# A change to a kernel

A Trainium2 kernel in raw Bass. Each change is traced through the code before it is run; then its result is given, and at the end why.

## The inputs

From the reference program:

~~~python
D_MODEL = 1024
BATCH = 1
SEQ = 512
DEPTH = 1
CHUNK = 64
EPS = 1e-6
A_HEADS = 8
A_KV_HEADS = 2
A_HEAD_DIM = 64
A_GROUP = A_HEADS // A_KV_HEADS
A_WINDOW = 128
A_WINDOW_CHUNKS = A_WINDOW // CHUNK
REL_BUCKETS = 32
REL_MAX_DIST = 128
B_HEADS = 4
B_KEY_DIM = 128
B_VAL_DIM = 128
B_CONV = 4
B_CONV_CH = 2 * B_HEADS * B_KEY_DIM + B_HEADS * B_VAL_DIM
MEM_LEN = 256
X_HEADS = 4
X_HEAD_DIM = 128
N_GROUPS = 4
EXPERTS_PER_GROUP = 8
N_EXPERTS = N_GROUPS * EXPERTS_PER_GROUP
TOP_K_IN_GROUP = 2
D_EXPERT = 256
IN_SIZES = (A_HEADS * A_HEAD_DIM, A_KV_HEADS * A_HEAD_DIM, A_KV_HEADS * A_HEAD_DIM,
            B_HEADS * B_KEY_DIM, B_HEADS * B_KEY_DIM, B_HEADS * B_VAL_DIM, B_HEADS * B_VAL_DIM,
            B_HEADS, B_HEADS, D_MODEL, D_MODEL)
IN_COLS = sum(IN_SIZES)
kernel_name = "hybrid_swa_gdn_hmoe_block"
~~~

The reference program's inputs, by name, type and shape:

~~~text
x: float32 [1, 512, 1024]
mem: float32 [1, 256, 1024]
rel_bias_table: float32 [32, 8]
norm_mix_g: float32 [1, 1024]
w_in: float32 [1, 1024, 4872]
a_sink: float32 [1, 8]
b_conv_w: float32 [1, 4, 1536]
b_A_log: float32 [1, 4]
b_dt_bias: float32 [1, 4]
b_norm_g: float32 [1, 128]
w_up_a: float32 [1, 512, 1024]
w_up_b: float32 [1, 512, 1024]
w_out: float32 [1, 1024, 1024]
norm_x_g: float32 [1, 1024]
norm_mem_g: float32 [1, 1024]
w_cq: float32 [1, 1024, 512]
w_ck: float32 [1, 1024, 512]
w_cv: float32 [1, 1024, 512]
w_co: float32 [1, 512, 1024]
norm_ffn_g: float32 [1, 1024]
w_group_router: float32 [1, 1024, 4]
b_group_router: float32 [1, 4]
w_expert_router: float32 [1, 1024, 32]
b_expert_router: float32 [1, 32]
w_exp_gate: float32 [1, 32, 1024, 256]
w_exp_up: float32 [1, 32, 1024, 256]
w_exp_down: float32 [1, 32, 256, 1024]
norm_final_g: float32 [1024]
~~~

## The kernel

This version passes the check below. Parts that the changes do not touch are left out, as marked.

~~~python
from contextlib import ExitStack
import numpy as np
import concourse.bass as bass
from concourse import mybir
F32 = mybir.dt.float32
F32R = mybir.dt.float32r
I32 = mybir.dt.int32
ALU = mybir.AluOpType
ACT = mybir.ActivationFunctionType
AX = mybir.AxisListType.X
P = 128
T = 512
NT = T // P
D = 1024
KD = D // P
EPS = 1e-6
A_HEADS, A_DIM, WIN = 8, 64, 64
A_KEYS = 3 * WIN
BIAS_W = 192
B_HEADS = 4
X_HEADS = 4
MEM = 256
NM = MEM // P
BUCKETS = 32
EXPERTS, GROUPS, PER_GROUP, FE = 32, 4, 8, 256
CAP = 64
# ... lines 27 to 44 left out
C_AQ, C_AK, C_BQ, C_BZ, C_AB, C_GA, C_GB = 0, 512, 768, 2304, 2816, 2824, 3848
# ... lines 46 to 85 left out
def job_order():
    jobs = [("vec",)] + [("hT", "mix", t, q) for t in range(NT) for q in range(2)]
# ... lines 88 to 113 left out
    for t in range(NT):
        other += [[("sc", t, 0), ("sc", t, 2)], [("sc", t, 1), ("sc", t, 3)]] + [[g] for g in gates[2 * t:2 * t + 2]]
        other += [[("pt", t, g)] for g in range(4 if t else 2)] + [[("pv", t)]]
    n = 0
    for k, job in enumerate(delta):
        jobs.append(job)
        while n < len(other) and n * len(delta) < (k + AHEAD) * len(other):
            jobs += other[n]
            n += 1
# ... lines 123 to 142 stand in the diff
ON_ACT = {"o2", "tAT", "w", "u", "ty", "ga", "gb", "pt", "pv", "aq", "ak", "av", "ck", "cq", "xs", "xp"}
def split(job):
    return job[0] in ("conv", "z", "ak", "ua", "ub", "wo", "cq", "co") or (job[0] == "gb" and job[1] >= 2)
def emptied_by(job):
    return "act" if job[0] in ON_ACT or job[:2] == ("hT", "ffn") else "dve"
def chunks_of(job):
    k = job[0]
    if k == "conv":
        return [("w_in", C_BQ + 256 * (job[1] // 2))]
    if k == "z":
        return [("w_in", C_BZ + 256 * job[1])]
# ... lines 154 to 174 left out
def program(nc, x, mem, rel_bias_table, norm_mix_g, w_in, a_sink, b_conv_w, b_A_log, b_dt_bias, b_norm_g,
# ... lines 176 to 178 left out
    jobs = job_order()
    at = {job: n for n, job in enumerate(jobs)}
    nth = {}
# ... lines 182 to 193 stand in the diff
    for job in jobs:
        for c in chunks_of(job):
# ... lines 196 to 200 left out
    for job in jobs:
        for c in chunks_of(job):
            first_use.setdefault(c, job)
# ... lines 204 to 210 stand in the diff
    h_rows = nc.dram_tensor("h_rows", (T, D), F32, kind="Internal").ap()
    slot_dest = nc.dram_tensor("slot_dest", (SLOTS, 1), I32, kind="Internal").ap()
    y_half = nc.dram_tensor("y_half", (2 * 2 * T, D // 2), F32, kind="Internal").ap()
    with ExitStack() as ctx:
        def sb(name, shape, dt=F32):
            return ctx.enter_context(nc.sbuf_tensor(name, shape, dt))
        def sem(name):
            return ctx.enter_context(nc.semaphore(name))
        bank = ctx.enter_context(nc.psum_tensor("bank", [P, BANKS, 512], F32))
        xres = sb("xres", [P, NT, D])
        hT = sb("hT", [P, KD, T])
        mT = hT
        rows = sb("rows", [P, 2, D])
# ... lines 224 to 226 left out
        TINY = 960
        tiny = sb("tiny", [P, TINY])
        rt = sb("rt", [P, 1280])
        arena_words = 32768
        with nc.sbuf_tensor("arena", [P, arena_words], F32) as arena:
            pass
# ... lines 233 to 240 stand in the diff
                assert top[0] <= limit, top[0]
                return a.rearrange(pattern, **kw) if pattern else a
            return cut
        cut = cutter(arena, arena_words)
        qkv = cut(12 * T, "p (i t) -> p i t", i=12)
        gate_a = cut(8 * T, "p (i t) -> p i t", i=8)
# ... lines 247 to 252 left out
        av = cut(NT * P, "p (i t) -> p i t", i=NT)
        bias = rows[:, :, :].rearrange("p t d -> p (t d)")[:, 0:A_HEADS * A_KEYS].rearrange("p (h k) -> p h k", h=A_HEADS)
# ... lines 255 to 262 left out
        state = cut(T, "p (h l) -> p h l", h=B_HEADS)
        o_sb = cut(2 * T, "p (b h l) -> p b h l", b=2, h=B_HEADS)
# ... lines 265 to 267 left out
        memT = arena[:, 10240:12288].rearrange("p (k m) -> p k m", k=KD)
        cqT = arena[:, 12288:14336].rearrange("p (h t) -> p h t", h=X_HEADS)
# ... lines 270 to 278 stand in the diff
        xgT = cut(2 * KD * CAP, "p (b k s) -> p b k s", b=2, k=KD)
        gated = rt[:, 0:P]
        hid = gated
        gate_th = gated
        hidT = rt[:, P:2 * P]
        ysb = rows[:, :, :].rearrange("p t (b n) -> p (t b) n", n=512)[:, 0:DEEP]
        cut = cutter(tiny, TINY)
        cols = cut(4 * KD + 48)
        gcol = {k: cols[:, KD * n:KD * n + KD] for n, k in enumerate(("mix", "x", "mem"))}
        gcol["ffn"] = cols[:, 3 * KD + 48:4 * KD + 48]
        sink = cut(A_HEADS)
        a_log, dt_b = cut(B_HEADS), cut(B_HEADS)
        gain_b = cut(P)
# ... lines 292 to 300 stand in the diff
        w_rt = cut(KD * 36, "p (k c) -> p k c", k=KD)
        b_grp, b_exp = cut(GROUPS), cut(EXPERTS)
        slot_iota, dest_id, half_id = cut(CAP), cut(2 * NT), cut(1)
# ... lines 304 to 308 left out
        top_e, sel_e = cut(NT * 8, "p (t n) -> p t n", t=NT), cut(2 * NT, "p (t j) -> p t j", t=NT)
        oh = [cut(128, "p (t e) -> p t e", t=NT) for _ in range(3)]
        before = cut(160, "p (t e) -> p t e", t=NT + 1)
# ... lines 312 to 318 left out
        cut = cutter(cst, K_COLS, K_M1T * P)
        at_slot = [cut(NT * CAP, "p (t s) -> p t s", t=NT) for _ in range(2)]
        dest_of = [cut(NT * EXPERTS, "p (t e) -> p t e", t=NT) for _ in range(2)]
# ... lines 322 to 328 left out
        ident = const(K_ID)
        def over_heads(m):
            return m.rearrange("p (o l) -> p o l", o=1).to_broadcast([P, B_HEADS, P])
        def per_head(s, c, n=P):
            return s[:, 4 * c:4 * c + 4].rearrange("p (h o) -> p h o", o=1).to_broadcast([P, B_HEADS, n])
# ... lines 334 to 341 left out
        h_hi_ready = {k: sem("h_hi_" + k) for k in ("mix", "gb", "x", "y", "m", "ox")}
        h_lo_ready = {k: sem("h_lo_" + k) for k in ("mix", "gb", "x", "y", "m")}
# ... lines 344 to 346 left out
        squared = sem("squared")
        rstd_ready = sem("rstd_ready")
        rows_ready = sem("rows_ready")
        hrow_ready = sem("hrow_ready")
        hrow_out = [sem("hrow_out0"), sem("hrow_out1")]
# ... lines 352 to 369 left out
        xmax_ready, xprob_ready = sem("xmax_ready"), sem("xprob_ready")
        merged_ready = sem("merged_ready")
        res_ready = sem("res_ready")
        grp_ready, grp_exp = sem("grp_ready"), sem("grp_exp")
# ... lines 374 to 380 stand in the diff
        turned, turned_sb = sem("turned"), sem("turned_sb")
        gu_done, gth_ready, hid_ready = sem("gu_done"), sem("gth_ready"), sem("hid_ready")
# ... lines 383 to 392 left out
        step = {k: sem("step_" + k) for k in ("act", "dve", "pool")}
        def steps(eng, own):
            counted = {}
            def count(s):
# ... lines 397 to 401 left out
            def after(ins, s=own):
                ins.then_inc(s, 1)
                eng.wait_ge(s, count(s))
# ... lines 405 to 408 left out
        def job_done(eng, job):
            eng.wait_ge(done, at[job] + 1)
        def job_empty(eng, job):
            eng.wait_ge(emptied[emptied_by(job)], nth[job])
# ... lines 413 to 429 left out
        def zs_of(job):
            _, n, tp = job
# ... lines 432 to 489 left out
        def _(sp):
            for t in range(NT):
                sp.dma_start(xres[:, t, :], x[0, t * P:(t + 1) * P, :]).then_inc(x_in[t], 16)
            def load_part(b, i):
                sp.dma_start(expert_parts(b)[i], expert_sources(b)[i]).then_inc(w_loaded[b], 16)
            for n, c in enumerate(chunks):
                if n >= RING:
                    chunk_free(sp, chunks[n - RING])
                if n == 0:
                    lead_dst, lead_src = chunk(c).rearrange("p (k c) -> p k c", k=KD), w_in[0, :, c[1]:c[1] + 256].rearrange("(k p) c -> p k c", p=P)
                    sp.dma_start(lead_dst[:, 0:4], lead_src[:, 0:4]).then_inc(lead_in, 16)
                for lo in (0, HALF):
# ... lines 502 to 504 left out
                    sp.dma_start(dst, src).then_inc(chunk_in[n % RING], 16)
                if n == RING - 1:
                    for dst, src in small:
                        sp.dma_start(dst, src).then_inc(small_in, 16)
                if n == RING + 1:
                    for dst, src in late:
                        sp.dma_start(dst, src).then_inc(late_in, 16)
                if n == place[("w_in", C_GB)] + 1:
                    job_empty(sp, ("sc", NT - 1, 3))
                    sp.dma_start(rows[:, :, :], mem[0].rearrange("(t p) d -> p t d", p=P)).then_inc(mem_in, 16)
                if n == place[("wo", 768)]:
                    sp.wait_ge(merged_ready, KD)
# ... lines 517 to 523 stand in the diff
            load_part(3, 0)
            load_part(3, 2)
            chunk_free(sp, chunks[-1])
            for i in range(3):
                load_part(UNROLL - 1, i)
            job_done(sp, ("xs", NT - 1, 1))
# ... lines 530 to 537 left out
            sp.dma_start(gain_out, norm_final_g.rearrange("(o d) -> o d", o=1).to_broadcast([P, D])).then_inc(gains_in, 16)
            def load_expert(i, b):
                parts, sources = expert_parts(b), expert_sources(i * UNROLL + b)
                sp.wait_ge(w_loaded[(b - 2) % UNROLL], i * 48 + (48 if b >= 2 else 0))
                sp.sem_inc(loading, 1)
                sp.wait_ge(gu_done, i * UNROLL + (b + 1 - UNROLL))
                for n in range(2):
                    sp.dma_start(parts[n], sources[n]).then_inc(w_loaded[b], 16)
                sp.wait_ge(down_done, i * UNROLL + (b + 1 - UNROLL))
                sp.dma_start(parts[2], sources[2]).then_inc(w_loaded[b], 16)
# ... lines 548 to 553 left out
            with sp.If(most > CAP):
                sp.wait_ge(down_done, EXPERTS)
                sp.wait_ge(listed, 16 * 2 * NT)
                for r, e, n in rounds(sp):
                    sp.wait_ge(more_down, n + 1)
                    for lo in (0, CAP):
                        sp.dma_start(y_all[lo:lo + CAP, :], slot_dest.rearrange("(s e) o -> s (e o)", e=EXPERTS)[bass.ds(r * CAP, CAP), :]).then_inc(more_idx_in, 16)
                    for part, src in zip(expert_parts(UNROLL - 1), expert_sources(e)):
                        sp.dma_start(part, src).then_inc(more_w, 16)
                sp.wait_ge(more_out, 16 * MORE)
            for b in range(DEEP):
                sp.wait_ge(y_out[b], y_total(b))
            y_of_tile = y_half.rearrange("(j t p h) c -> t p j (h c)", j=2, t=NT, h=2)
            for t in range(NT):
                for j in range(2):
                    sp.dma_start(arena[:, (2 * t + j) * D:(2 * t + j + 1) * D], y_of_tile[t, :, j, :]).then_inc(y_in[t], 16)
            for t in range(NT):
                sp.wait_ge(*((early_fin, t + 1) if t < 2 else (fin_ready, t - 1)))
                sp.dma_start(out[0, t * P:(t + 1) * P, :], xres[:, t, :]).then_inc(out_done, 16)
            sp.wait_ge(out_done, 16 * NT)
        @block.gpsimd
# ... lines 575 to 580 stand in the diff
                pool.wait_ge(chunk_in[place[c] % RING], 32 * (place[c] // RING + 1))
                pool.wait_ge(w_hi, m + 1)
# ... lines 583 to 595 left out
            for job in jobs:
# ... lines 597 to 599 left out
                if job == ("z", 0, 0):
                    pool.wait_ge(squared, NT)
# ... lines 602 to 630 left out
                if k == "G":
                    b = c % 2
                    pool.wait_ge(dec_exp, c + 1)
                    if c >= 2:
                        job_done(pool, ("tAT", c - 2))
                    after(pool.tensor_tensor(work["a"][:, b], work["e"][:, b], over_heads(const(K_STRICT)), ALU.mult), dec_ready)
                    after(pool.tensor_tensor(work["e"][:, b], work["e"][:, b], over_heads(const(K_INCL)), ALU.mult), dec_ready)
                if k == "tAT":
                    b = c % 2
                    pool.wait_ge(a_ready, c + 1)
# ... lines 641 to 655 stand in the diff
            last_row, last_half = pool.to_reg(T - 1), pool.to_reg(2 * 2 * T - 1)
            def column(table, rows_of, i, b):
# ... lines 658 to 695 left out
            with pool.If(most > CAP):
# ... lines 697 to 701 left out
                for r, e, n in rounds(pool):
# ... lines 703 to 706 left out
                    pool.tensor_scalar(y_idx[0], y_idx[1], 2.0, half_id, ALU.mult, ALU.add).then_inc(more_idx, 1)
                    pool.wait_ge(more_idx, n * 5 + 2)
                    pool.sem_inc(gathering, 1)
                    pool.tensor_scalar(y_idx[0], y_idx[0], -2.0 * PAD, None, ALU.add).then_inc(more_idx, 1)
                    pool.tensor_scalar(idx[1][0:CAP, :], y_idx[1][0:CAP, :], float(T), float(T), ALU.is_ge, ALU.mult).then_inc(more_idx, 1)
# ... lines 712 to 728 left out
        def _(pe):
            def chunk_here(c):
                pe.wait_ge(chunk_in[place[c] % RING], 32 * (place[c] // RING + 1))
            def sums(o, pairs):
                for n, (l, r) in enumerate(pairs):
                    ins = pe.matmul(o, l, r, start=(n == 0), stop=(n == len(pairs) - 1))
                return ins
# ... lines 736 to 748 left out
            def emit(job):
                k, o = job[0], bank_of(job)
                oh4 = o.rearrange("p (h l) -> p h l", h=4)
# ... lines 752 to 764 left out
                if k == "hT":
                    _, phase, t, q = job
# ... lines 767 to 784 left out
                if k in ("ga", "gb"):
                    off = P * (job[1] % 2)
                    if split(job):
                        if job[1] == 2:
                            pe.wait_ge(h_hi_ready["gb"], 4)
                            pe.wait_ge(h_lo_ready["gb"], 4)
# ... lines 791 to 850 left out
                if k == "sc":
                    _, t, g = job
# ... lines 853 to 866 left out
                if k == "pt":
                    _, t, g = job
# ... lines 869 to 889 left out
                if k in ("G", "kk", "qk", "tA", "tk", "tAT", "tv", "w", "u", "o1", "o2", "S", "ty", "P", "PX"):
# ... lines 891 to 922 left out
                    for h in range(B_HEADS):
# ... lines 924 to 935 left out
                        turn = {"tA": lambda: w["x"][:, h], "tAT": lambda: w["a"][:, h], "tk": lambda: qkv[:, 4 + h, tok],
# ... lines 937 to 942 left out
                if k in ("ua", "ub"):
                    f = job[1]
                    if f == 0:
                        for sems in (h_hi_ready, h_lo_ready):
                            pe.wait_ge(sems["y"], 1 if k == "ua" else 2)
                    off, first = P * (f % 4), 0 if k == "ua" else 4
                    return split_sums(o, [(w_parts(c0, kk, off, P, 4), h_parts(first + kk)) for kk in range(4)])
                if k == "wo":
                    _, q, tp = job
# ... lines 952 to 959 left out
                if k == "ck":
                    job_empty(pe, ("hT", "mem", NM - 1, 1))
                    for i in range(2):
                        ins = sums(o[:, MEM * i:MEM * i + MEM], [(wide(chunks_of(job)[0])[:, kk, P * i:P * i + P], memT[:, kk, :]) for kk in range(KD)])
# ... lines 964 to 969 stand in the diff
                if k == "cq":
                    h = job[1]
                    pe.wait_ge(h_hi_ready["x"], 2 * NT)
                    pe.wait_ge(h_lo_ready["x"], NT)
                    pe.wait_ge(pool_lo_ready["x"], NT)
                    return split_sums(o, [(w_parts(c0, kk, P * (h % 2), P), h_parts(kk)) for kk in range(KD)])
# ... lines 976 to 997 stand in the diff
                    job_empty(pe, ("xv", t))
                    pe.wait_ge(h_hi_ready["ox"], t + 1)
                    return split_sums(o, [(h_parts(kk, slice(t * P, (t + 1) * P)), w_parts(c0, kk, 0, 512, 4)) for kk in range(4)])
                if k == "rt":
                    t = job[1]
                    job_empty(pe, ("hT", "ffn", t, 1))
                    if t == 0:
                        pe.wait_ge(w_rt_ready, 1)
# ... lines 1006 to 1012 stand in the diff
                        pairs.append((const(K_ONES), before[:, t, :]))
                    return sums(o[:, 0:EXPERTS], pairs)
# ... lines 1015 to 1020 stand in the diff
                                                start=(t == 0 and j == 0), stop=(t == NT - 1 and j == 1), skip_group_check=True)
                    return ins
                if k == "most":
                    pe.wait_ge(before_ready, NT)
                    return sums(o[:, 0:EXPERTS], [(const(K_ONES), before[:, NT, :])])
# ... lines 1026 to 1034 left out
            def turn(b, s):
# ... lines 1036 to 1043 left out
            def gate_up(b, x, s):
                gate, up, _ = expert_parts(b)
# ... lines 1046 to 1059 left out
            def expert(i, b, turn_next):
# ... lines 1061 to 1066 left out
                pe.transpose(bank[:, 2, 0:P], hid, ident).then_inc(hidT_done, 1)
# ... lines 1068 to 1077 left out
            with pe.If(most > CAP):
                pe.sem_inc(more_down, 1)
                pe.wait_ge(y_sb, EXPERTS + 2)
                for r, e, n in rounds(pe):
# ... lines 1082 to 1087 left out
                    pe.transpose(bank[:, 2, 0:P], hid, ident).then_inc(more_hidT, 1)
# ... lines 1089 to 1092 left out
        def _(act):
            after, _, _, _ = steps(act, step["act"])
            def copy(o, i, s, scale=1.0):
                after(nc.scalar.activation(o, i, ACT.Copy, scale=scale), s)
# ... lines 1097 to 1109 left out
            def norm_rows(phase, tiles, source):
# ... lines 1111 to 1125 left out
                for t in range(tiles):
                    act.wait_ge(rstd_ready, {"mem": 1, "x": 2 + t // 2}[phase])
# ... lines 1128 to 1136 left out
            for n, job in enumerate(jobs):
                k, o = job[0], bank_of(job)
                oh4 = o.rearrange("p (h l) -> p h l", h=4)
# ... lines 1140 to 1153 left out
                if k == "bias":
                    act.wait_ge(biasf_ready, 1)
                    act.dma_start(bias_rows, bias_f[0:A_HEADS, :].rearrange("p (o c) -> p o c", o=1).to_broadcast([A_HEADS, WIN, BIAS_W])).then_inc(bias_out, 16)
                if job == ("conv", 8):
                    act.wait_ge(bias_out, 16)
                    act.wait_ge(bias_clear, 1)
                    for lo in (0, WIN):
                        src = bass.AP(tensor=bias_rows.tensor, offset=bias_rows.offset + WIN - 1,
                                      ap=[[BIAS_W - 1, WIN], [WIN * BIAS_W, A_HEADS], [1, 2 * WIN]])
                        act.dma_start(bias[lo:lo + WIN, :, lo:lo + 2 * WIN], src).then_inc(bias_in, 16)
# ... lines 1164 to 1214 left out
                if k == "G":
                    act.wait_ge(diff_ready, c + 1)
                    after(nc.scalar.activation(work["e"][:, c % 2], work["e"][:, c % 2], ACT.Exp), dec_exp)
                if k == "tAT":
                    copy(work["at"][:, c % 2], oh4, e)
                if k == "w":
                    copy(work["w"][:, c % 2], oh4, e, scale=-1.0)
                if k == "u":
# ... lines 1223 to 1229 stand in the diff
                if k == "ub":
                    for kk in [c] if c < 4 else range(4, KD) if c == KD - 1 else []:
                        job_done(act, job)
                        act.wait_ge(merged_ready, kk + 1)
                        copy(h_hi[:, kk, :], mT[:, kk, :], h_hi_ready["m"])
                if job == ("gb", 5):
                    act.wait_ge(mem_in, 16)
                    job_done(act, ("pt", NT - 1, 3))
                    norm_rows("mem", NM, lambda t: rows[:, t, :])
                if k == "ck":
                    copy(ckT[:, 2 * c:2 * c + 2, :], o.rearrange("p (h m) -> p h m", h=2), e)
                if k == "wo" and job[1] == 3:
                    job_empty(act, job)
                    for t in (2 * c, 2 * c + 1):
                        base = NORM_TILES["x"]
                        after(nc.scalar.activation(rows[:, t % 2, :], xres[:, t, :], ACT.Square, accum_out=squares[:, base + t:base + t + 1]), squared)
# ... lines 1246 to 1284 stand in the diff
                    act.wait_ge(grp_ready, 2)
                    after(nc.scalar.activation(r4, r4, ACT.Exp), grp_exp)
            act.sem_inc(y_sb, 2)
            def act_experts(i, count):
                for b in range(count):
                    e1, y = i * UNROLL + b + 1, b % DEEP
                    act.wait_ge(gu_done, e1)
                    nc.scalar.activation(gate_th, bank[:, 1, 0:P], ACT.Tanh, scale=0.5).then_inc(gth_ready, 1)
# ... lines 1293 to 1296 left out
            for b in range(2):
                act.wait_ge(hrow_out[b], 16 * NT // 2)
# ... lines 1299 to 1303 left out
            with act.If(most > CAP):
# ... lines 1305 to 1307 left out
                for r, e, n in rounds(act):
                    act.wait_ge(more_gu, n + 1)
                    nc.scalar.activation(gate_th, bank[:, 1, 0:P], ACT.Tanh, scale=0.5).then_inc(more_gth, 1)
# ... lines 1311 to 1322 left out
        def _(dve):
            after, mark, tell, counted = steps(dve, step["dve"])
            tt, ts, stt = nc.vector.tensor_tensor, nc.vector.tensor_scalar, nc.vector.scalar_tensor_tensor
# ... lines 1326 to 1334 left out
            def rms(base, n, s=None):
                dve.wait_ge(squared, base + n)
                after(ts(var[:, 0:n], squares[:, base:base + n], 1.0 / D, EPS, ALU.mult, ALU.add))
                rsqrt(rstd[:, base:base + n], var[:, 0:n], n, s)
# ... lines 1339 to 1355 left out
            for job in jobs:
                k, o, c = job[0], bank_of(job), job[-1]
                oh4 = o.rearrange("p (h l) -> p h l", h=4)
# ... lines 1359 to 1382 left out
                if k == "hT" and mine:
                    _, phase, t, q = job
# ... lines 1385 to 1446 left out
                if k == "sc":
                    _, t, g = job
# ... lines 1449 to 1524 left out
                if k in ("ua", "ub"):
# ... lines 1526 to 1531 left out
                    else:
                        after(stt(out=g, in0=g, scalar=1.0, in1=o, op0=ALU.add, op1=ALU.mult), e)
                        dve.wait_ge(e, nth[("ua", c)])
# ... lines 1535 to 1538 left out
                if k == "wo":
                    _, q, tp = job
                    xs = xres[:, 2 * tp:2 * tp + 2, 256 * q:256 * q + 256]
                    after(stt(out=xs, in0=o.rearrange("p (t c) -> p t c", t=2), scalar=0.5, in1=xs, op0=ALU.mult, op1=ALU.add), e)
                    if (q, tp) == (3, 1):
                        rms(NORM_TILES["x"] + 2, 2, rstd_ready)
                if job == ("gb", 0):
                    job_done(dve, ("o2", NT - 1))
                    for n in range(4):
# ... lines 1548 to 1554 stand in the diff
                if k == "xv":
                    dve.wait_ge(h_hi_ready["ox"], c + 1)
                    s = (slice(0, P), slice(0, 4), slice(c * P, (c + 1) * P))
                    after(tt(h_lo[s], oh4, h_hi[s].bitcast(F32), ALU.subtract), e)
                if k == "cv":
                    after(nc.vector.tensor_copy(cv[:, c, :], o), e)
                if job == ("cv", 0):
                    dve.wait_ge(late_in, LATE)
                    after(tt(w_rt[:, :, :], w_rt[:, :, :], gcol["ffn"].rearrange("p (k o) -> p k o", o=1).to_broadcast([P, KD, 36]), ALU.mult), w_rt_ready)
                if k == "gb" and c == 6:
                    rms(NORM_TILES["mem"], NM, rstd_ready)
# ... lines 1566 to 1589 stand in the diff
                    after(stt(out=l_e[:, c, :], in0=o[:, GROUPS:36], scalar=r, in1=b_exp, op0=ALU.mult, op1=ALU.add))
                    tell(e)
                    after(nc.vector.max(top_g, l_g[:, c, :]))
                    after(nc.vector.max_index(top_gi, top_g, l_g[:, c, :]))
                    after(nc.vector.tensor_copy(sel_g, top_gi[:, 0:1]))
                    after(ts(pen, cst[:, K_GIOTA:K_GIOTA + GROUPS], sel_g, 1.0, ALU.is_equal, ALU.subtract))
                    le = l_e[:, c, :].rearrange("p (g i) -> p g i", g=GROUPS)
                    after(stt(out=le, in0=pen.rearrange("p (g o) -> p g o", o=1).to_broadcast([P, GROUPS, PER_GROUP]), scalar=BIG, in1=le, op0=ALU.mult, op1=ALU.add))
                    after(nc.vector.max(top_e[:, c, :], l_e[:, c, :]))
                    after(nc.vector.max_index(top_ei, top_e[:, c, :], l_e[:, c, :]))
                    after(nc.vector.tensor_copy(sel_e[:, c, :], top_ei[:, 0:2]))
# ... lines 1601 to 1610 stand in the diff
                    tell(e)
                    for j in range(2):
                        after(ts(at_slot[j][:, c, :], slot_iota, pos_f[j][:, c:c + 1], None, ALU.is_equal), list_ready if j else step["dve"])
                if k == "ls":
                    after(ts(junk_e[0:CAP, :], o[0:CAP, 0:EXPERTS], float(T - PAD), -float(T), ALU.is_ge, ALU.mult))
                    after(stt(out=idx_all[0:CAP, :], in0=o[0:CAP, 0:EXPERTS], scalar=float(PAD), in1=junk_e[0:CAP, :], op0=ALU.add, op1=ALU.add), idx_ready)
# ... lines 1617 to 1637 left out
            def dve_experts(i, count):
                for b in range(count):
# ... lines 1640 to 1643 left out
                    nc.vector.scalar_tensor_tensor(out=gated, in0=gate_th, scalar=1.0, in1=bank[:, 1, 0:P], op0=ALU.add, op1=ALU.mult).then_inc(step["dve"], 1)
                    dve.wait_ge(step["dve"], e1 + counted[step["dve"].name])
# ... lines 1646 to 1653 left out
            with dve.If(most > CAP):
                for r, e, n in rounds(dve):
# ... lines 1656 to 1658 left out
                    nc.vector.scalar_tensor_tensor(out=gated, in0=gate_th, scalar=1.0, in1=bank[:, 1, 0:P], op0=ALU.add, op1=ALU.mult).then_inc(more_gated, 1)
# ... lines 1660 to 1664 left out
            def add(t):
# ... lines 1666 to 1692 left out
~~~

## The check

Each version is built for the chip and then run in the instruction-level simulator with its race detector on. The run must end, and the outputs must be finite and agree with the reference within bounds. A version can fail by a data race, a semaphore race, a deadlock, NaN or inf, wrong values, a read of memory that it has not written, or a refusal by the build. The simulator fills memory that was never written with NaN and refuses most reads of bytes that still belong to an earlier tile. The race detector takes semaphore waits and drains, with what follows from them, as order. Queue order serves between TensorE's matmuls and transposes, except in the row-tile case below; on another engine it does not order a compute instruction's write after an earlier compute instruction's read, whatever the distance. It also counts as data races, when nothing orders them, two engines on one PSUM bank and 32-partition quadrant, reads included; two matmuls from different row tiles of one tiling mode into one bank and quadrant; and two Pool instructions in which different Q7 cores both read or both write the same 16 partitions, the cores being counted from each operand's start partition. A wait on an engine's compute instruction covers its earlier compute instructions. Most reads of SBUF or PSUM bytes last written under another tensor's name are refused, padding included.

## Change 1, to the kernel above

~~~diff
--- before.py
+++ after.py
@@ -123,20 +123,21 @@
     jobs += [job for unit in other[n:] for job in unit]
     jobs += [("gb", f) for f in range(3)] + [("ty", 2), ("ty", 3)] + [("gb", f) for f in range(3, 8)]
     jobs += [("hT", "mem", t, q) for t in range(NM) for q in range(2)]
-    jobs += [("ck", 0), ("ck", 1)]
+    jobs += [("cv", 0), ("cv", 1)]
     jobs += [(k, f) for k in ("ua", "ub") for f in range(8)]
     jobs += [("wo", q, tp) for q in range(4) for tp in range(2)]
     turn = [[("hT", "x", t, q) for q in range(2)] for t in range(NT)]
-    jobs += [("cv", 0)] + turn[0] + turn[1] + turn[2] + turn[3] + [("cv", 1)]
-    jobs += [("cq", 0), ("cq", 1), ("xs", 0, 0), ("cq", 2), ("xs", 1, 0), ("cq", 3), ("xs", 0, 1), ("xs", 1, 1)]
-    tail = [("xp", 0), ("xs", 2), ("xv", 0), ("xp", 1), ("co", 0), ("xs", 3), ("xv", 1), ("T", 0), ("co", 1), ("rt", 0),
-            ("xp", 2), ("xv", 2), ("T", 1), ("co", 2), ("rt", 1), ("pos", 0), ("xp", 3), ("xv", 3), ("T", 2), ("rt", 2)]
+    jobs += [("ck", 0)] + turn[0] + turn[1] + turn[2] + turn[3] + [("ck", 1)]
+    for hp in range(2):
+        jobs += [("cq", 2 * hp), ("cq", 2 * hp + 1)] + [("xs", t, hp) for t in range(NT)]
+    tail = [("xp", 0), ("xp", 1), ("xv", 0), ("xp", 2), ("xv", 1), ("co", 0), ("xp", 3), ("xv", 2), ("T", 0), ("co", 1), ("rt", 0),
+            ("xv", 3), ("T", 1), ("co", 2), ("rt", 1), ("pos", 0), ("T", 2)]
     for stage, t in tail:
         if stage in ("xv", "rt", "pos"):
             jobs.append((stage, t))
         else:
             jobs += [("hT", "ffn", t, q) if stage == "T" else (stage, t, q) for q in range(2)]
-    jobs += [("co", 3, 0), ("pos", 1), ("co", 3, 1), ("pos", 2), ("hT", "ffn", 3, 0), ("hT", "ffn", 3, 1), ("rt", 3), ("pos", 3)]
+    jobs += [("co", 3, 0), ("rt", 2), ("pos", 1), ("co", 3, 1), ("pos", 2), ("hT", "ffn", 3, 0), ("hT", "ffn", 3, 1), ("rt", 3), ("pos", 3)]
     jobs += [("ls",), ("most",)]
     return jobs
 SOFTMAX_LEAD, NORM_LEAD = 3, 3
@@ -182,12 +183,14 @@
     for who in ("act", "dve"):
         for n, job in enumerate(j for j in jobs if emptied_by(j) == who):
             nth[job] = n + 1
-    xmax_count, xsum_count, count = {}, {}, 0
-    for job in jobs:
-        if job[0] == "xs":
+    xmax_count, xsum_count, sums_after, count = {}, {}, {}, 0
+    for hp in range(2):
+        for t in range(NT):
+            job = ("xs", t, hp)
             xmax_count[job] = count = count + 1
-            if job[2] == 1:
-                xsum_count[job[1]] = count = count + 1
+            sums_after[job] = [("xs", t - 1, hp)] * (t > 0) + [job] * (t == NT - 1)
+            for summed in sums_after[job]:
+                xsum_count[summed] = count = count + 1
     softmax_at = {jobs[at[("pt", t, 0)] - SOFTMAX_LEAD]: t for t in range(NT)}
     norm_at = {jobs[at[("ty", c)] - NORM_LEAD]: c for c in (0, 2)}
     chunks, last_use = [], {}
@@ -204,7 +207,7 @@
     split_chunks = [c for c in chunks if split(first_use[c])]
     part_of = {c: m for m, c in enumerate(split_chunks)}
     split_at = {}
-    said = {("w_in", C_GB + 256): ("gb", 1), ("ua", 0): ("ck", 0), ("co", 512): ("xp", 0, 0)}
+    said = {("w_in", C_GB + 256): ("gb", 1), ("ua", 0): ("cv", 0), ("co", 512): ("xp", 0, 0)}
     for m, c in enumerate(split_chunks[1:], 1):
         split_at[said.get(c) or first_use[split_chunks[m - 1]]] = m
     bias_rows = nc.dram_tensor("bias_rows", (A_HEADS, WIN, BIAS_W), F32, kind="Internal").ap()
@@ -233,8 +236,9 @@
         sb("arena_below", [P, arena_words // 2])
         h_hi, h_lo = sb("h_hi", [P, KD, T], F32R), sb("h_lo", [P, KD, T], F32R)
         w_part = sb("w_part", [P, 2, 2, CHUNK_W], F32R)
+        tiny_at = [0]
         def cutter(buf, limit, start=0):
-            top = [start]
+            top = [start] if buf is not tiny else tiny_at
             def cut(words, pattern=None, **kw):
                 a = buf[:, top[0]:top[0] + words]
                 top[0] += words
@@ -270,9 +274,10 @@
         ckT = arena[:, 14336:15360].rearrange("p (h m) -> p h m", h=X_HEADS)
         cv = arena[:, 15360:16384].rearrange("p (m c) -> p m c", m=NM)
         hT_flat = hT[:, :, :].rearrange("p k t -> p (k t)")
-        prob = [hT_flat[:, D * n:D * n + D].rearrange("p (h m) -> p h m", h=X_HEADS) for n in range(2)]
-        probT = hT_flat[:, 2 * D:3 * D].rearrange("p (h m t) -> p h m t", h=X_HEADS, m=NM)
-        x_turned = [hT_flat[:, lo:lo + D].rearrange("p (k t) -> p k t", k=KD) for lo in (3 * D, 3 * D, 0, 3 * D)]
+        x_row = [hT_flat[:, D * t:D * t + D] for t in range(NT)]
+        prob = [r.rearrange("p (h m) -> p h m", h=X_HEADS) for r in x_row]
+        x_turned = [r.rearrange("p (k t) -> p k t", k=KD) for r in x_row]
+        probT = [rows[:, n, :].rearrange("p (h m t) -> p h m t", h=X_HEADS, m=NM) for n in range(2)]
         gain_out = arena[:, arena_words - D:arena_words]
         cut = cutter(hT[:, :, :].rearrange("p k t -> p (k t)"), KD * T)
         xg = cut(DEEP * D, "p (b d) -> p b d", b=DEEP)[0:CAP]
@@ -292,9 +297,10 @@
         w_ab = cut(KD * 32, "p (k c) -> p k c", k=KD)
         table = cut(A_HEADS)
         squares, var, rstd, newton = cut(20), cut(32), cut(32), cut(32)
+        xstat = tiny[:, tiny_at[0]:tiny_at[0] + 16 * NT]
         th16 = [cut(16) for _ in range(14)]
         (sp_m, sp_n, g_tok, beta, g_cum, g_last, gam, e_last, e_kd, s_bk, s_bgk, s_kd, s_bv, s_q) = th16
-        rk16, neg_a, o_scale, one = cut(16), cut(B_HEADS), cut(16), cut(1)
+        rk16, neg_a, o_scale, one, neg_half = cut(16), cut(B_HEADS), cut(16), cut(1), cut(1)
         ss_qk = cut(32)
         stat, sums8, o_stat = cut(32), cut(A_HEADS), cut(16)
         cut = cutter(rt, 1280)
@@ -374,7 +380,7 @@
         before_ready = sem("before_ready")
         oh_ready, slots_ready = sem("oh_ready"), sem("slots_ready")
         listed, list_ready, idx_ready = sem("listed"), sem("list_ready"), sem("idx_ready")
-        w_rt_ready = sem("w_rt_ready")
+        w_rt_ready, ffn_rstd, dest_ready = sem("w_rt_ready"), sem("ffn_rstd"), sem("dest_ready")
         w_loaded = [sem(f"w_loaded{b}") for b in range(UNROLL)]
         idx_set, gathering, turning, loading = sem("idx_set"), sem("gathering"), sem("turning"), sem("loading")
         gathered = [sem(f"gathered{b}") for b in range(UNROLL)]
@@ -517,7 +523,7 @@
                     for i in range(3):
                         load_part(0, i)
                 if n == place[("co", 0)]:
-                    job_done(sp, ("cv", 1))
+                    job_done(sp, ("ck", 1))
                     for i in range(3):
                         load_part(1, i)
             job_done(sp, ("cq", X_HEADS - 1))
@@ -575,6 +581,7 @@
         def _(pool):
             after, _, _, _ = steps(pool, step["pool"])
             after(pool.memset(w_ab[:, :, 8:32], 0.0), ab_clear)
+            after(pool.memset(neg_half, -0.5))
             def low_part(m):
                 c = split_chunks[m]
                 parts_free(pool, m)
@@ -641,15 +648,30 @@
                     after(pool.tensor_tensor(work["x"][:, b], work["a"][:, b], over_heads(const(K_LEVEL)), ALU.mult))
                     job_empty(pool, job)
                     after(pool.tensor_tensor(work["xt"][:, b], work["at"][:, b], over_heads(const(K_M1T)), ALU.mult), x0_ready)
+                if k == "xs":
+                    _, t, hp = job
+                    pool.wait_ge(xmax_ready, xsum_count[job])
+                    pr, over = prob[t][:, 2 * hp:2 * hp + 2], xstat[:, 16 * t + 12 + 2 * hp:16 * t + 14 + 2 * hp]
+                    after(pool.tensor_tensor(pr, pr, over.rearrange("p (h o) -> p h o", o=1).to_broadcast([P, 2, MEM]), ALU.mult), xprob_ready)
+                if k == "co" and c == 1:
+                    n = 10 + job[1]
+                    v, y, y2 = var[:, n:n + 1], rstd[:, n:n + 1], newton[:, n:n + 1]
+                    pool.wait_ge(squared, n + 1)
+                    after(pool.tensor_scalar(v, squares[:, n:n + 1], 1.0 / D, EPS, ALU.mult, ALU.add))
+                    after(pool.tensor_tensor(y, v, neg_half, ALU.pow))
+                    after(pool.tensor_tensor(y2, y, y, ALU.mult))
+                    after(pool.tensor_tensor(y2, y2, v, ALU.mult))
+                    after(pool.tensor_scalar(y2, y2, -0.5, 1.5, ALU.mult, ALU.add))
+                    after(pool.tensor_tensor(y, y, y2, ALU.mult), ffn_rstd)
                 if k == "rt":
-                    t = c
-                    pool.wait_ge(hrow_ready, t + 1)
-                    pool.dma_start(h_rows[t * P:(t + 1) * P, :], rows[:, t % 2, :]).then_inc(hrow_out[t % 2], 16)
-                if k == "xs" and c == 1:
-                    pool.wait_ge(xmax_ready, xsum_count[job[1]])
-                    pr = prob[job[1] % 2]
-                    after(pool.tensor_tensor(pr, pr, per_head(stat, 3 + 4 * (job[1] % 2), MEM), ALU.mult), xprob_ready)
-            job_done(pool, ("rt", NT - 1))
+                    if c == 0:
+                        after(pool.memset(before[:, 0, :], 0.0))
+                    pool.wait_ge(oh_ready, 2 * c + 2)
+                    after(pool.tensor_tensor(before[:, c + 1, :], before[:, c, :], oh[2][:, c, :], ALU.add), before_ready)
+                    for j in range(2):
+                        after(pool.tensor_scalar(dest_of[j][:, c, :], oh[j][:, c, :], dest_id[:, j * NT + c:j * NT + c + 1], None, ALU.mult), dest_ready if j else step["pool"])
+                    pool.wait_ge(hrow_ready, c + 1)
+                    pool.dma_start(h_rows[c * P:(c + 1) * P, :], x_row[c]).then_inc(hrow_out[c % 2], 16)
             for b in range(2):
                 pool.wait_ge(hrow_out[b], 16 * NT // 2)
             pool.wait_ge(idx_ready, 1)
@@ -964,6 +986,7 @@
                     return ins
                 if k == "cv":
                     m = job[1]
+                    job_empty(pe, ("hT", "mem", NM - 1, 1))
                     for i, c in enumerate(chunks_of(job)):
                         ins = sums(o[:, 256 * i:256 * i + 256], [(memT[:, kk, m * P:(m + 1) * P], wide(c)[:, kk, :]) for kk in range(KD)])
                     return ins
@@ -976,22 +999,23 @@
                 if k == "xs":
                     _, t, hp = job
                     job_empty(pe, ("cq", 2 * hp + 1))
+                    job_empty(pe, ("ck", hp))
                     for i in range(2):
                         h = 2 * hp + i
                         ins = sums(o[:, MEM * i:MEM * i + MEM], [(cqT[:, h, t * P:(t + 1) * P], ckT[:, h, :])])
                     return ins
                 if k == "xp":
                     _, t, hp = job
-                    pe.wait_ge(xprob_ready, t + 1)
+                    pe.wait_ge(xprob_ready, NT * hp + t + 1)
                     for i in range(4):
                         h, m = 2 * hp + i // 2, i % 2
-                        ins = pe.transpose(oh4[:, i], prob[job[1] % 2][:, h, m * P:(m + 1) * P], ident)
+                        ins = pe.transpose(oh4[:, i], prob[t][:, h, m * P:(m + 1) * P], ident)
                     return ins
                 if k == "xv":
                     t = job[1]
                     job_empty(pe, ("xp", t, 1))
                     for h in range(X_HEADS):
-                        ins = sums(oh4[:, h], [(cv[:, m, h * P:(h + 1) * P], probT[:, h, m, :]) for m in range(NM)])
+                        ins = sums(oh4[:, h], [(cv[:, m, h * P:(h + 1) * P], probT[t % 2][:, h, m, :]) for m in range(NM)])
                     return ins
                 if k == "co":
                     _, t, n = job
@@ -1006,7 +1030,7 @@
                     return sums(o[:, 0:36], [(x_turned[t][:, kk, :], w_rt[:, kk, :]) for kk in range(KD)])
                 if k == "pos":
                     t = job[1]
-                    pe.wait_ge(oh_ready, t + 1)
+                    pe.wait_ge(oh_ready, 2 * t + 1)
                     pairs = [(const(K_STRICT), oh[2][:, t, :])]
                     if t:
                         pe.wait_ge(before_ready, t)
@@ -1015,6 +1039,7 @@
                 if k == "ls":
                     for t in range(NT):
                         pe.wait_ge(list_ready, t + 1)
+                        pe.wait_ge(dest_ready, t + 1)
                         for j in range(2):
                             for lo in (0, CAP):
                                 ins = pe.matmul(o[lo:lo + CAP, 0:EXPERTS], at_slot[j][:, t, :], dest_of[j][:, t, :],
@@ -1223,7 +1248,7 @@
                     copy(u_sb[:, :, :], oh4, e)
                 if k == "ty":
                     copy(ybT[:, :, c * P:(c + 1) * P], oh4, e)
-                if job == ("ck", 0):
+                if job == ("cv", 0):
                     for n, (y, need) in enumerate(((yaT, ("pv", NT - 1)), (ybT, ("ty", NT - 1)))):
                         job_empty(act, need)
                         copy(h_hi[:, 4 * n:4 * n + 4, :], y, h_hi_ready["y"])
@@ -1246,39 +1271,36 @@
                     if c == 1:
                         norm_rows("x", NT, lambda t: xres[:, t, :])
                 if k == "cq":
-                    copy(cqT[:, c, :], o, e)
+                    copy(cqT[:, c, :], o, e, scale=float(P) ** -0.5)
                 if k == "xs":
                     _, t, hp = job
                     act.wait_ge(xmax_ready, xmax_count[job])
-                    if t >= 2 and hp == 0:
-                        job_done(act, ("xp", t - 2, 1))
                     if t == 0 and hp == 0:
                         act.wait_ge(h_lo_ready["x"], NT)
                         act.wait_ge(pool_lo_ready["x"], NT)
                     for i in range(2):
-                        h, so = 2 * hp + i, 16 * (t % 2)
-                        ins = nc.scalar.activation(prob[t % 2][:, h, :], o[:, MEM * i:MEM * i + MEM], ACT.Exp, bias=stat[:, so + 4 + h:so + 5 + h],
-                                                   scale=float(P) ** -0.5, accum_out=stat[:, so + 8 + h:so + 9 + h])
+                        h, so = 2 * hp + i, 16 * t
+                        ins = nc.scalar.activation(prob[t][:, h, :], o[:, MEM * i:MEM * i + MEM], ACT.Exp, bias=xstat[:, so + 4 + h:so + 5 + h],
+                                                   accum_out=xstat[:, so + 8 + h:so + 9 + h])
                         after(ins, e if i else step["act"])
                 if k == "xp":
-                    if job[1] and c == 0:
-                        job_done(act, ("xv", job[1] - 1))
-                    copy(probT[:, 2 * c:2 * c + 2, :, :].rearrange("p h m t -> p (h m) t"), oh4, e)
+                    if job[1] >= 2 and c == 0:
+                        job_done(act, ("xv", job[1] - 2))
+                    copy(probT[job[1] % 2][:, 2 * c:2 * c + 2, :, :].rearrange("p h m t -> p (h m) t"), oh4, e)
                 if k == "xv":
                     job_done(act, job)
                     copy(h_hi[:, 0:4, c * P:(c + 1) * P], oh4, h_hi_ready["ox"])
                 if k == "co" and c == 1:
                     t = job[1]
                     job_empty(act, job)
-                    if t >= 2:
-                        act.wait_ge(hrow_out[t % 2], 16)
-                    after(nc.scalar.activation(rows[:, t % 2, :], xres[:, t, :], ACT.Square, accum_out=squares[:, 10 + t:11 + t]), squared)
+                    after(nc.scalar.activation(x_row[t], xres[:, t, :], ACT.Square, accum_out=squares[:, 10 + t:11 + t]), squared)
                 if job[:2] == ("hT", "ffn"):
                     _, _, t, q = job
                     copy(x_turned[t][:, 4 * q:4 * q + 4, :], oh4, e)
                 if k == "rt":
-                    act.wait_ge(rstd_ready, 4 + c)
-                    copy(rows[:, c % 2, :], xres[:, c, :], hrow_ready, scale=rstd[:, 10 + c:11 + c])
+                    act.wait_ge(ffn_rstd, c + 1)
+                    job_done(act, job)
+                    copy(x_row[c], xres[:, c, :], hrow_ready, scale=rstd[:, 10 + c:11 + c])
                 if k == "most":
                     act.wait_ge(grp_ready, 1)
                     after(nc.scalar.activation(g1[:, :, :], g1[:, :, :], ACT.Exp), grp_exp)
@@ -1548,7 +1570,7 @@
                         s = (slice(0, P), slice(2 * n, 2 * n + 2))
                         after(nc.vector.tensor_copy(h_hi[s], hT[s]), h_hi_ready["gb"])
                         after(tt(h_lo[s], hT[s], h_hi[s].bitcast(F32), ALU.subtract), h_lo_ready["gb"])
-                if job == ("ck", 0):
+                if job == ("cv", 0):
                     for n, y in enumerate((yaT, ybT)):
                         dve.wait_ge(h_hi_ready["y"], n + 1)
                         after(tt(h_lo[:, 4 * n:4 * n + 4, :], y, h_hi[:, 4 * n:4 * n + 4, :].bitcast(F32), ALU.subtract), h_lo_ready["y"])
@@ -1566,24 +1588,19 @@
                 if k == "xs":
                     _, t, hp = job
                     job_done(dve, job)
-                    so = 16 * (t % 2)
-                    nm = stat[:, so + 4 + 2 * hp:so + 6 + 2 * hp]
-                    after(nc.vector.tensor_reduce(stat[:, 0:2], o.rearrange("p (h m) -> p h m", h=2), AX, ALU.max))
-                    if t >= 2 and hp == 0:
-                        dve.wait_ge(xprob_ready, t - 1)
-                    after(ts(nm, stat[:, 0:2], -float(P) ** -0.5, None, ALU.mult), xmax_ready)
-                    if hp == 1:
-                        job_empty(dve, job)
-                        after(nc.vector.reciprocal(stat[:, so + 12:so + 16], stat[:, so + 8:so + 12]), xmax_ready)
+                    after(nc.vector.tensor_reduce(xstat[:, 16 * t + 4 + 2 * hp:16 * t + 6 + 2 * hp], o.rearrange("p (h m) -> p h m", h=2), AX, ALU.max, negate=True), xmax_ready)
+                    for summed in sums_after[job]:
+                        job_empty(dve, summed)
+                        so = 16 * summed[1] + 8 + 2 * hp
+                        after(nc.vector.reciprocal(xstat[:, so + 4:so + 6], xstat[:, so:so + 2]), xmax_ready)
                 if k == "co":
                     _, t, n = job
                     xs = xres[:, t, 512 * n:512 * n + 512]
                     after(tt(xs, xs, o, ALU.add), e)
                 if k == "rt":
-                    rms(10 + c, 1, rstd_ready)
                     if c == 0:
                         after(nc.vector.memset(l_g[:, :, :], -BIG))
-                        after(nc.vector.memset(before[:, 0, :], 0.0))
+                    dve.wait_ge(ffn_rstd, c + 1)
                     job_done(dve, job)
                     r = rstd[:, 10 + c:11 + c]
                     after(stt(out=l_g[:, c, 0:GROUPS], in0=o[:, 0:GROUPS], scalar=r, in1=b_grp, op0=ALU.mult, op1=ALU.add))
@@ -1601,10 +1618,7 @@
                     iota = cst[:, K_IOTA:K_IOTA + EXPERTS]
                     after(ts(oh[0][:, c, :], iota, sel_e[:, c, 0:1], None, ALU.is_equal))
                     after(stt(out=oh[2][:, c, :], in0=iota, scalar=sel_e[:, c, 1:2], in1=oh[0][:, c, :], op0=ALU.is_equal, op1=ALU.add), oh_ready)
-                    after(ts(oh[1][:, c, :], iota, sel_e[:, c, 1:2], None, ALU.is_equal))
-                    after(tt(before[:, c + 1, :], before[:, c, :], oh[2][:, c, :], ALU.add), before_ready)
-                    for j in range(2):
-                        after(ts(dest_of[j][:, c, :], oh[j][:, c, :], dest_id[:, j * NT + c:j * NT + c + 1], None, ALU.mult))
+                    after(ts(oh[1][:, c, :], iota, sel_e[:, c, 1:2], None, ALU.is_equal), oh_ready)
                 if k == "pos":
                     for j in range(2):
                         after(stt(out=junk_e, in0=oh[j][:, c, :], scalar=1.0, in1=o[:, 0:EXPERTS], op0=ALU.mult, op1=ALU.mult, accum_out=pos_f[j][:, c:c + 1]))
~~~

### Trace

1. Hunks, in order. Jobs: cv moves before ua/ub, ck 0 and ck 1 move around the x turn, xs runs per head pair, and the tail is reordered. Counts: `sums_after`, with xsum per (t, hp). `said` names cv 0. `cutter` keeps the tiny top in `tiny_at`. hT views: `x_row`, four `prob`, four `x_turned`; `probT` becomes two halves of `rows`. `xstat` lies over four th16 columns, and `neg_half` is new. Semaphores `ffn_rstd` and `dest_ready` are new. SP waits for ck 1. Pool gains `neg_half`, the softmax scaling per (t, hp), the ffn rstd, `before` and `dest_of`. PE, ACT and DVE get matching waits and indices.

2. Does tiny still fit? In words: cols 80, sink 8, a_log and dt_b 8, gain_b 128, w_ab 256, table 8, squares to newton 116, th16 224, then 16+4+16+1+1, ss_qk 32, then 32+8+16. The printed cuts total 954 of 960. `tiny_at[0]` is read before th16 is cut, so xstat's 64 words are sp_m, sp_n, g_tok and beta, all of the delta phase. DVE first writes xstat after `job_done(dve, job)` of xs(0,0). PE reaches that behind cq, which waits on `pool_lo_ready["x"]` and `h_hi_ready["x"]`, so the old readers are behind it.

3. xmax counts. hp=0: t0 max 1; t1 max 2, sum of t0 3; t2 max 4, sum of t1 5; t3 max 6, sum of t2 7, sum of t3 8. hp=1 runs 9 to 16. DVE does the reduce, then loops over `sums_after[job]`, in that same order. At t3 it increments to 6 and then waits `job_empty(dve, summed)` for xs(3,0); ACT needs only 6 there. There is no cycle.

4. Columns for t=2, hp=1: negated maxima at 32+6..8, ACT bias at 32+4+h, sums at 32+8+h, reciprocals at 32+14..16, and Pool reads 16t+12+2hp = 46..48. These agree. cqT carries the scale 128^-0.5, so the negated max needs none and the Exp drops its scale. The value is unchanged.

5. `xprob_ready`: Pool follows job order, so (t, hp) is increment 4hp+t+1, and PE waits `NT * hp + t + 1`. Pool's wait on `xsum_count[job]` comes after DVE saw ACT's Exp done, so prob[t] is written before Pool scales it.

6. Is hT free for four probs? At xs(0,0), now the first xs, ACT waits `h_lo_ready["x"]` and `pool_lo_ready["x"]` to NT. That covers all later tiles. The lifetime of x_row[t] is prob, then Square junk at co(t,1), then x_turned, then h row. PE's transposes of prob[t] ended before ACT copied xp(t,1) out, which precedes co(t,1) on ACT. x_turned follows Square behind `after`'s own wait. For the h row, `job_done(act, job)` of rt stands before the write. Pool DMAs it after `hrow_ready` c+1.

7. Two of the removed waits: `act.wait_ge(hrow_out[t % 2], 16)` guarded rows reuse, and the DMA source now has its own row. `job_done(pool, ("rt", NT - 1))` guarded gathers into hT; Pool now waits hrow_ready 4, which is behind rt 3 done, and hrow_out at 32 each. Both are covered.

8. probT in rows: x-phase transposes read rows earlier. PE issues xp after them, and matmuls complete in program order by the Trainium skill's TensorE page. xp(2,0) waits xv 0 and xp(3,0) waits xv 1; the tail puts xv 0 before xp 2 and xv 1 before xp 3. There is no cycle.

9. cv early: PE gained `job_empty(pe, ("hT", "mem", NM - 1, 1))`, so memT is written. ACT's split of y at cv 0 overwrites h_hi; ACT emptied gb 7 first, hence PE's gb reads ended. DVE waits `h_hi_ready["y"]` before h_lo, then copies cv 0. The cv bytes, arena 15360:16384, are now written before ua. Which cut owned them is in left-out lines. A y tensor there would be safe, since DVE splits it before the copy. A gate there cannot be excluded from the print.

10. ck 0 is emptied by ACT behind `norm_rows("x")`, which presumably waits on the first turns. PE issues ck 0, then tiles 0 and 1 of the turn, five jobs in all. With eight banks no turn there needs ck 0's bank. BANKS itself is left out.

11. memT is last read by ck 1, and SP's load_part(1) waits for ck 1. ck 1 precedes cq and co in chunk order, so SP does not wait on a chunk behind it. PE's xs waits `job_empty(pe, ("ck", hp))`, so ckT is written.

12. ffn rstd on Pool. At co(t,1), squared reaches 10+t+1 after ACT's Square: four mix, two mem, four x tiles come first. The pow has [P, 1] SBUF operands; `neg_half` was set at Pool's start under the same tensor. The Trainium skill does not say whether Pool takes pow. The Newton step y(1.5 - 0.5 v y²) is right. Each step goes through `after`, so reads and rewrites of y2 are ordered. DVE and ACT wait `ffn_rstd` c+1, and c=3 arrives at co(3,1) before rt 3.

13. Deadlock in the tail. Pool order: co(0,1), co(1,1), rt 0, co(2,1), rt 1, rt 2, co(3,1), rt 3. At rt 2 it waits oh_ready 6 from DVE and hrow_ready 3 from ACT; both reach rt 2 before co(3,1) and need from Pool only ffn_rstd 3, given at co(2,1). This closes. T 3 comes after co(3,1).

14. `oh_ready` now counts two per tile: PE's pos t waits 2t+1, after oh[2]; Pool waits 2c+2, after oh[1]. before_ready t for pos t comes from Pool's rt t-1, and `most` gets 4. `dest_of` is read by ls after dest_ready t+1, the second of the two Pool writes. dest_id reaches Pool through its own small_in wait at z(0,0).

15. The chunk split at ua 0 moves to cv 0: PE's cv jobs need neither w_part nor that chunk, so they finish. co 0 splits at cq 2 (part freed by cq 1), co 512 at xp(0,0) (freed by cq 3).

16. Weighing: no printed line gives a race or a cycle. Risks are Pool's pow and the owner of the cv bytes. The riskiest new access is ACT's row write over x_turned, closed by `job_done(act, job)` in rt. The forecast is a pass.

Verdict before the run: it passes the check (chance of passing: 77 in 100).

### Result

The version deadlocked.

~~~text
DeadlockException: Deadlock detected!
simulate(): machine quiescent with 8 timeline(s) still parked — deadlock:
  Core 0: ACT waits for DVE, DVE waits for PE, PE waits for ACT.
  The program has branches, so an instruction said to be still to come may never run.
  Core 0: ACT is stuck at I-5472 (Activation, kernel.py:1121): emptied_dve (Sem133) is 168 and must be >= 169. DVE I-7020 (TensorTensor, kernel.py:1408) would add 1, but DVE is stuck at it; 22 more instructions would add to it.
  Core 0: DVE is stuck at I-7020 (TensorTensor, kernel.py:1408): done (Sem131) is 228 and must be >= 229. PE I-3745 (Matmult, kernel.py:802) would add 1, but comes 4 instructions after I-3741, where PE is stuck; 51 more instructions would add to it.
  Core 0: PE is stuck at I-3741 (EventSemaphore, just before kernel.py:802): emptied_act (Sem132) is 59 and must be >= 60. ACT I-5475 (Activation, kernel.py:1121) would add 1, but comes 2 instructions after I-5472, where ACT is stuck; 29 more instructions would add to it.
  Core 0: PL is stuck at I-641 (TensorTensor, kernel.py:594): h_hi_x (Sem119) is 7 and must be >= 8. ACT I-5472 (Activation, kernel.py:1121) would add 1, but ACT is stuck at it.
  Core 0: SP is stuck at I-176 (DMACopy, kernel.py:511): done (Sem131) is 228 and must be >= 230. PE I-3745 (Matmult, kernel.py:802) would add 1, but comes 4 instructions after I-3741, where PE is stuck; 51 more instructions would add to it.
~~~

## Trying a fix

PE is stuck on `emptied_act` 59, needing 60; ACT on `emptied_dve` 168, needing 169; DVE on `done` 228, needing 229. Counting jobs back from the end, 51 follow `("hT", "x", 3, 1)`, so it is the 229th. The 60th job emptied by ACT is `("ck", 0)`, the 221st, eight earlier and likely in the same PSUM bank. ACT, inside its x-phase work at wo(3, 1), needs the last turned half (`h_hi_x` 7, not 8) before it reaches ck 0. The line `[("ck", 0)] + turn[0]` set this off: DVE emptied `cv` there before. A repair must put ck 0 fewer than eight jobs before the last turn. After `turn[0]`, that turn follows a DVE-emptied job in its bank, and chunk order and later positions stay.

~~~diff
--- before.py
+++ after.py
@@ -128,5 +128,5 @@
     jobs += [("wo", q, tp) for q in range(4) for tp in range(2)]
     turn = [[("hT", "x", t, q) for q in range(2)] for t in range(NT)]
-    jobs += [("ck", 0)] + turn[0] + turn[1] + turn[2] + turn[3] + [("ck", 1)]
+    jobs += turn[0] + [("ck", 0)] + turn[1] + turn[2] + turn[3] + [("ck", 1)]
     for hp in range(2):
         jobs += [("cq", 2 * hp), ("cq", 2 * hp + 1)] + [("xs", t, hp) for t in range(NT)]
~~~

With eight banks in rotation, the last turn now reuses the bank of hT x(0, 0), which DVE empties, and ck 0's bank is next wanted by cq 0, after all turns. The tail keeps its positions, and its waits close on recount. Left-out uses of ck 0 are a small risk. The larger one is a race or refusal that the deadlock hid, in the early cv bytes or in Pool's pow. A pass is more likely than not. Chance of passing: 75 in 100.

The patched version passed the check.

The run confirms that moving `ck` 0 behind `turn[0]` breaks the ring and that no second fault hid behind it; the patched version was not run on a chip. It cures the fault and adds no wait. It gives up `ck` 0 as PE work ahead of the first turns. "must put ck 0 fewer than eight jobs before the last turn" is too narrow: a place ahead of the last `wo` job also breaks this ring. The bank rotation and the body of `norm_rows` are left out.

## Why change 1 failed

The rule comes from the code and the message: an in-order queue cannot reach a release that stands behind a wait depending on it. Before the change `cv` 0 stood in that place, and DVE, whose queue meets it before the x turns, emptied it.

A chip would hang too (not run): these are real semaphore waits, and the Trainium skill's page on hangs lists unsatisfiable waits as a cause.

The trace in hindsight. Step 10 went wrong. It says "PE issues ck 0, then tiles 0 and 1 of the turn, five jobs in all", but the new line reads `[("ck", 0)] + turn[0] + turn[1] + turn[2] + turn[3] + [("ck", 1)]`. Eight turns follow `ck` 0, and with eight banks in rotation the eighth comes back to its bank.

The step noted that ACT reaches `ck` 0 only behind `norm_rows("x")`, yet assumed without checking that this needs only the first turns. The call passes `NT`, PE waits `h_hi_ready["x"]` to `2 * NT`, and `emptied_by` gives the x turns to DVE. Those lines gave reason to suspect the ring, though the copies themselves stand in left-out lines.

The swap also changed the emptying engine, since `ck` is in `ON_ACT` and `cv` is not. Step 16's statement that no printed line gives a cycle left this open. Pool's `pow`, named there as a risk, is also in the patched version, which passed.

To carry over. When a change moves a job to another place in a shared job order, check which engine empties its PSUM bank, what that engine must finish first in its own order, and whether any of that work needs a job that reuses the bank.
